# A change to a kernel

A Trainium2 kernel in raw Bass. Each change is traced through the code before it is run; then its result is given, and at the end why.

## The inputs

From the reference program:

~~~python
D_MODEL = 1024
BATCH = 1
SEQ = 512
DEPTH = 2
HEAD_DIM_ATTN = 64
N_HEADS_SB = 8
N_HEADS_DIL = 8
WIDTH_SB = N_HEADS_SB * HEAD_DIM_ATTN
WIDTH_DIL = N_HEADS_DIL * HEAD_DIM_ATTN
ATTN_WIDTH = WIDTH_SB + WIDTH_DIL
DIL_CONFIGS = ((128, 1), (512, 4), (2048, 16))
Q_BLOCK = 128
NUM_BUCKETS = 32
MAX_DISTANCE = 2048
N_HEADS_MLSTM = 8
HEAD_DIM_MLSTM = D_MODEL // N_HEADS_MLSTM
MLSTM_WIDTH = N_HEADS_MLSTM * HEAD_DIM_MLSTM
MLSTM_CHUNK = 128
CONV_WIDTH = 4
FORGET_BIAS_LO = 3.0
FORGET_BIAS_HI = 6.0
D_FF = 2816
N_EVEN = (DEPTH + 1) // 2
N_ODD = DEPTH // 2
EPS = 1e-6
RMS_EPS = 1e-6
LN_EPS = 1e-5
MIX_WIDTH = D_MODEL
POOL_WIDTH = MIX_WIDTH // 2
POOL_WINDOWS = (2, 4, 8, 16)
POOL_GROUPS = len(POOL_WINDOWS)
POOL_GROUP_DIM = POOL_WIDTH // POOL_GROUPS
SSM_WIDTH = MIX_WIDTH - POOL_WIDTH
SSM_GROUP_DIM = 16
SSM_GROUPS = SSM_WIDTH // SSM_GROUP_DIM
SSM_STATE = 64
DT_MIN = 0.001
DT_MAX = 0.1
CONV_CHANNELS = D_MODEL
CONV_KERNEL = 31
N_EVEN_2 = (DEPTH + 1) // 2
def setup_inputs(seed=0):
    out = dict(first_inputs(seed))
    for name, value in second_inputs(seed + 1).items():
        if name != "x":
            out[name + "_2"] = value
    return out
def setup_inputs(seed=0):
    import zlib
    import numpy as np
    out = dict(_drawn_inputs(seed))
    spreads = {}
    factors = {'mlstm_head_g': 21.919,
     'even_norm_2': 3.741,
     'pool_scale_2': 7.115,
     'ssm_log_dt_2': 41.688,
     'ssm_a_re_2': 64.0,
     'ssm_a_im_2': 37.752,
     'ssm_b_re_2': 55.376,
     'ssm_b_im_2': 50.432,
     'ssm_c_re_2': 54.648,
     'ssm_c_im_2': 51.72,
     'odd_norm_2': 4.361,
     'conv_b_2': 22.722,
     'conv_ln_g_2': 18.569,
     'conv_ln_b_2': 51.012}
    for name, (base, spread) in spreads.items():
        noise = np.random.default_rng([zlib.crc32(name.encode()), seed]).standard_normal(out[name].shape)
        drawn = base * np.exp(spread * noise) if base else spread * noise
        out[name] = jnp.asarray(drawn.astype(out[name].dtype))
    for name, factor in factors.items():
        out[name] = (out[name] * factor).astype(out[name].dtype)
    return out
~~~

## The kernel

This version passes the check below. Parts that the changes do not touch are left out, as marked.

~~~python
from contextlib import ExitStack
import numpy as np
import concourse.bass as bass
from concourse import mybir
F32 = mybir.dt.float32
F32R = mybir.dt.float32r
ALU = mybir.AluOpType
ACT = mybir.ActivationFunctionType
AX = mybir.AxisListType
P = 128
T = 512
D = 1024
KD = D // P
FF = 2816
KF = FF // P
DN = (8, 8, 6)
NB_BUCKETS = 32
RING = 4
SLOT = KD * P
HEADS = 8
EPS_RMS = 1e-6
EPS_LN = 1e-5
CONV_K = 31
PAD = CONV_K - 1
POOL_TAPS = 7
MCONV_K = 4
NSTATE_T = 16
TWO_PI = 6.2831845
ROUND = 12582912.0
NEG = -1e30
STRIP_W = 5 * P
OFF = (0, 512, 896, 1152)
PACKED = 1280
SECTIONS = []
for _name, _kinds in (("ffn0", "f"), ("attn", "a"), ("ffn1", "f"), ("ffn2", "f"), ("mlstm", "m"),
                      ("ffn3", "f"), ("even", "e"), ("odd", "o")):
    SECTIONS += {
# ... lines 38 to 43 left out
BLK, TILE = {}, {}
_b = _t = 0
for _name, _n in SECTIONS:
    BLK[_name], TILE[_name] = _b, _t
    _b += _n
    _t += KD if _name.endswith(("dn", "glu")) else _n
NBLK = dict(SECTIONS)
BLOCKS = _b
SPLIT = {}
_c = 0
for _name, _n in (("ffn0", 8), ("attn", 8), ("ffn1", 8), ("ffn2", 8), ("mlstm", 8), ("ffn3", 8), ("even", 8),
                  ("glu", 4), ("even.y", 8), ("odd", 8), ("odd.y", 8), ("final", 8)):
    SPLIT[_name] = _c
    _c += _n
TNO = {}
_c = 0
for _name, _n in SPLIT.items():
    TNO[_name] = _c
    _c += 0 if _name.startswith("ffn") else 4 if _name == "glu" else 8
NORMS = ["ffn0.pre", "ffn0.post", "attn.pre", "attn.post", "ffn1.pre", "ffn1.post", "ffn2.pre", "ffn2.post",
         "mlstm.pre", "mlstm.post", "ffn3.pre", "ffn3.post", "even.pre", "odd.pre", "odd.ln", "final"]
ACC = {n: i for i, n in enumerate(n for n in NORMS if n != "odd.ln")}
ACC_STEPS = KD + 1
PRE = [n for n in NORMS if not n.endswith(("post", "ln"))]
VEC = {}
# ... lines 69 to 74 left out
NVEC = _c
GCOL = {"ffn0.pre": 0, "ffn0.post": 8, "attn.pre": 16, "attn.post": 24, "ffn1.pre": 32, "ffn1.post": 40,
        "ffn2.pre": 48, "ffn2.post": 56, "mlstm.pre": 64, "mlstm.post": 72, "ffn3.pre": 80, "ffn3.post": 88,
        "even.pre": VEC["even_norm"], "odd.pre": VEC["odd_norm"], "final": VEC["final_norm"]}
C_ID, C_TRI, C_ONE, C_INV = 0, P, 2 * P, 3 * P
NCONST = C_INV + 64
def skewed(scratch):
    w = HEADS * STRIP_W
    return bass.AP(tensor=scratch.tensor, offset=scratch.offset + P - 1,
                   ap=[[w - 1, P], [STRIP_W, HEADS], [1, T]])
def build(nc, x_in, weights, vecs, consts, rel_bias, buckets, w_gates, pool_w, bst, cst, scratch, out):
    ctx = ExitStack()
    with ctx:
        def sem(name):
            return ctx.enter_context(nc.semaphore(name))
        def chunks(ap, n=None):
            return ap.rearrange("p (a n) -> p a n", n=n or T)
        def at(buf, i):
            return buf[:, bass.ds(i, 1), :].rearrange("p a n -> p (a n)")
        base = (nc.sbuf_base + 31) // 32 * 32
        X, XH, XL, HF, MIX = 0, 4096, 8192, 12288, 16384
        RAW = MIX + 24576
        WH, WL = RAW + RING * SLOT, RAW + RING * SLOT + 2 * SLOT
        REST = WL + 2 * SLOT
        def place(name, col, cols, dtype=F32):
            return nc.alloc_sbuf_tensor_at(name + "_sb", [P, cols], dtype, offset=base + 4 * col)
# ... lines 101 to 108 left out
        mix = place("mix", MIX, 24576)
        hh = chunks(place("hh", MIX, KF * T, F32R)[:, :])
        hl = chunks(place("hl", MIX + KF * T, KF * T, F32R)[:, :])
        raw = chunks(place("raw", RAW, RING * SLOT)[:, :], SLOT)
        wh = chunks(place("wh", WH, 2 * SLOT, F32R)[:, :], SLOT)
        wl = chunks(place("wl", WL, 2 * SLOT, F32R)[:, :], SLOT)
        wh_f, hh_f = wh.bitcast(F32), hh.bitcast(F32)
        rest = [REST]
        def sb(name, cols):
            rest[0] += cols
            return place(name, rest[0] - cols, cols)
# ... lines 120 to 124 left out
        small = sb("small", 320)
        wg = sb("wg", KD * 2 * HEADS)
        pw = sb("pw", T)
        sg = hf[:, 0:2, :]
# ... lines 129 to 134 left out
        def region(start, n):
            return mix[:, start:start + n]
# ... lines 137 to 139 left out
        vd = chunks(region(10240, 4 * T))
        strip = chunks(region(12288, HEADS * T))
        mqk = chunks(region(0, 16 * T))
        mv = region(8192, 4 * D).rearrange("p (a n) -> p a n", n=D)
# ... lines 144 to 151 left out
        banks = ctx.enter_context(nc.psum_tensor("banks", [P, 8, T], F32))
# ... lines 153 to 173 left out
        prep = sem("prep")
        prep_act = sem("prep_act")
        prep_pe = sem("prep_pe")
        strip_line = sem("strip_line")
# ... lines 178 to 275 left out
        POSTS = ["ffn0", "attn", "ffn1", "ffn2", "mlstm", "ffn3"]
        FREE0 = 4
        def g_of(name, c):
            col = GCOL[name] + c
            return vec[:, col:col + 1]
        def high_part(act, name, s, k=0):
            if isinstance(k, int) and BLK[name] + k + s + 2 >= BLOCKS:
                return
            act.wait_ge(w_loaded[(s + 2) % RING], 16 * (BLK[name] // RING + (s + 2) // RING + 1) + 4 * k)
            act.wait_ge(blocks_done, BLK[name] + s + 1 + k)
            act.activation(wh[:, s % 2, :], raw[:, (s + 2) % RING, :], ACT.Copy).then_inc(w_hi, 1)
        def low_part(pool, name, s, k=0):
            if isinstance(k, int) and BLK[name] + k + s + 2 >= BLOCKS:
                return
            pool.wait_ge(w_hi, BLK[name] + s + 3 + k)
            pool.tensor_tensor(wl[:, s % 2, :], raw[:, (s + 2) % RING, :], wh_f[:, s % 2, :],
                               ALU.subtract).then_inc(w_split, 1)
        def first_parts(eng, low):
            for s in range(2):
                if low:
                    eng.wait_ge(w_hi, s + 1)
                    eng.tensor_tensor(wl[:, s, :], raw[:, s, :], wh_f[:, s, :], ALU.subtract).then_inc(w_split, 1)
                else:
                    eng.wait_ge(w_loaded[s], 16)
                    eng.activation(wh[:, s, :], raw[:, s, :], ACT.Copy).then_inc(w_hi, 1)
        def low_parts(pool, name):
            with pool.Fori(0, NBLK[name] // 4) as i:
                for s in range(4):
                    low_part(pool, name, s, 4 * i)
        def split_high(act, key, n=KD, src=None, order=None):
            for j in range(n):
                c = order[j] if order else j
                act.wait_ge(t_ready, TNO[key] + j + 1)
                act.activation(xh[:, c, :], (hf if src is None else src)[:, c, :], ACT.Copy).then_inc(hi_ready, 1)
        def split_low(pool, key, n=KD, src=None, order=None):
            for j in range(n):
                c = order[j] if order else j
                pool.wait_ge(hi_ready, SPLIT[key] + j + 1)
                pool.tensor_tensor(xl[:, c, :], (hf if src is None else src)[:, c, :], xh_f[:, c, :],
                                   ALU.subtract).then_inc(xn_ready, 1)
        DT, XR, PHI, R_, EM, SER, MASK, E1, SI, S2, CO, NR, NI, KRE, KIM, DEN, TA, TB = range(0, 288, 16)
        NMX, LSUM, RL = 288, 296, 304
        def col(c, n=16):
            return small[:, c:c + n]
        lines = region(0, HEADS * STRIP_W).rearrange("p (h n) -> p h n", n=STRIP_W)
        bk = region(5120, 640)
        rb = region(5760, 8)
        rb8 = region(5768, 1024).rearrange("p (h n) -> p h n", n=P)
        LB = NB_BUCKETS + 1
        def prep_tensor(pe):
            pe.wait_ge(prep, 2)
            for hh in range(HEADS):
                if hh >= 2:
                    pe.wait_ge(prep_act, hh - 1)
                for half in range(2):
                    last = pe.matmul(banks[:, 2 * (hh % 2) + half, 0:320], rb8[0:LB, hh, :],
                                     bk[0:LB, 320 * half:320 * half + 320], start=True, stop=True)
                last.then_inc(prep_pe, 1)
        def prep_scalar(act):
            act.dma_start(bk[0:LB, :], buckets).then_inc(strip_line, 16)
            act.dma_start(rb[0:NB_BUCKETS, :], rel_bias).then_inc(strip_line, 16)
            act.dma_start(wg[:, :], w_gates).then_inc(strip_line, 16)
            act.dma_start(pw[:, :], pool_w).then_inc(strip_line, 16)
            first_parts(act, False)
            act.wait_ge(in_loaded, 48)
            act.activation(std[:, 0:1], vec[:, 0:1], ACT.Copy).then_inc(a_w, 1)
            act.activation(std[:, 1:2], vec[:, 0:1], ACT.Copy).then_inc(a_oev, 1)
            act.activation(std[:, 2:3], vec[:, 0:1], ACT.Copy).then_inc(a_oev2, 1)
            act.activation(std[:, 3:4], vec[:, 0:1], ACT.Copy).then_inc(a_tc, 1)
            act.activation(std[:, 4:5], vec[:, 0:1], ACT.Copy).then_inc(m_ebc, 1)
            act.activation(std[:, 5:6], vec[:, 0:1], ACT.Copy).then_inc(m_sqr, 1)
            act.activation(std[:, 6:7], vec[:, 0:1], ACT.Copy).then_inc(s_buc, 1)
            for hh in range(HEADS):
                act.wait_ge(prep_pe, hh + 1)
                act.activation(lines[:, hh, :].rearrange("p (a n) -> p a n", a=2),
                               banks[:, 2 * (hh % 2):2 * (hh % 2) + 2, 0:320], ACT.Copy).then_inc(prep_act, 1)
            act.wait_ge(prep_act, HEADS)
            act.dma_start(scratch, region(0, HEADS * STRIP_W)).then_inc(strip_out, 16)
            act.activation(col(DT), vec[:, VEC["log_dt"]:VEC["log_dt"] + 16], ACT.Exp).then_inc(prep_exp, 1)
            act.wait_ge(strip_out, 16)
            act.wait_ge(prep_x, 1)
            act.activation(col(E1), col(XR), ACT.Exp).then_inc(prep_exp, 1)
            act.activation(col(SI), col(PHI), ACT.Sin, scale=TWO_PI).then_inc(prep_exp, 1)
            act.activation(col(S2), col(PHI), ACT.Sin, scale=TWO_PI / 2).then_inc(prep_exp, 1)
        def prep_vector(dve):
            chain = [0]
            def link(ins):
                chain[0] += 1
                ins.then_inc(prep, 1)
                dve.wait_ge(prep, chain[0])
            link(dve.memset(rb[NB_BUCKETS:LB, :], 1.0))
            dve.wait_ge(strip_line, 64)
            link(dve.tensor_copy(rb8[0:LB, :, :], rb[0:LB, :].unsqueeze(2).to_broadcast([LB, HEADS, P])))
            dve.memset(eps[:, 0:1], EPS_RMS)
            dve.memset(eps[:, 1:2], EPS_LN)
            dve.memset(negones[:, :], -1.0).then_inc(tiles_freed, FREE0)
            dve.memset(rstd[:, 0:1], 0.0).then_inc(a_sadd, 2)
            dve.memset(rstd[:, 1:2], 0.0).then_inc(m_dm, 1)
            dve.memset(rstd[:, 2:3], 0.0).then_inc(m_p, 1)
            dve.memset(rstd[:, 3:4], 0.0).then_inc(m_dn, 1)
            dve.memset(rstd[:, 4:5], 0.0).then_inc(m_hid, 2)
            dve.memset(rstd[:, 5:6], 0.0).then_inc(s_rot, 2)
            dve.memset(rstd[:, 7:8], 0.0).then_inc(a_t, 2)
            dve.memset(rstd[:, 8:9], 0.0).then_inc(conv_act, 2)
            dve.memset(rstd[:, 11:12], 0.0).then_inc(h_lo, 2)
            dve.memset(rstd[:, 12:13], 0.0).then_inc(tap_sum, 1)
            dve.memset(rstd[:, 9:10], 0.0).then_inc(s_pr, 4)
            dve.memset(rstd[:, 10:11], 0.0).then_inc(s_ym, 2)
            dve.memset(rstd[:, 6:7], 0.0).then_inc(s_ych, 1)
            dve.wait_ge(in_loaded, 48)
            for c in (8, 40, 56, 88):
                dve.tensor_scalar(vec[:, c:c + 8], vec[:, c:c + 8], 0.5, None, ALU.mult).then_inc(halved, 1)
            dve.wait_ge(halved, 4)
            are, aim = (vec[:, VEC[n]:VEC[n] + 16] for n in ("a_re", "a_im"))
            tt = dve.tensor_tensor
            ts = dve.tensor_scalar
            dve.wait_ge(prep_exp, 1)
            link(tt(col(XR), are, col(DT), ALU.mult))
            link(tt(col(TA), aim, col(DT), ALU.mult))
            link(ts(col(TA), col(TA), float(1 / (2 * np.pi)), None, ALU.mult))
            link(ts(col(TB), col(TA), ROUND, ROUND, ALU.add, ALU.subtract))
            tt(col(PHI), col(TA), col(TB), ALU.subtract).then_inc(prep_x, 1)
            dve.wait_ge(prep_x, 1)
            link(ts(col(TA), col(XR), 0.5, -0.5, ALU.min, ALU.max))
            link(dve.memset(col(SER), 1.0))
            for k in range(9, 1, -1):
                link(dve.scalar_tensor_tensor(col(SER), col(SER), 1.0 / k, col(TA), ALU.mult, ALU.mult))
                link(ts(col(SER), col(SER), 1.0, None, ALU.add))
            link(tt(col(SER), col(SER), col(TA), ALU.mult))
            link(tt(col(MASK), col(TA), col(XR), ALU.is_equal))
            link(tt(col(SER), col(SER), col(MASK), ALU.mult))
            link(ts(col(MASK), col(MASK), -1.0, 1.0, ALU.mult, ALU.add))
# ... lines 408 to 429 left out
        def evac(eng, name, n, fn):
            with eng.Fori(0, n // 4) as i:
                for m in range(4):
                    high_part(eng, name, m, 4 * i)
                    fn(i, m).then_inc(tiles_freed, 1)
# ... lines 435 to 442 left out
        def zcols(kb):
            return (banks[:, 0, :], banks[:, 1, 0:384], banks[:, 2, 0:256], banks[:, 2, 256:384])[kb]
        def packed(buf, kb):
            return buf[:, OFF[kb]:OFF[kb] + T - P * kb]
        def two(buf):
            return buf[:, 0:T], buf[:, T:PACKED].rearrange("p (a n) -> p a n", a=2)
        def attention_in_scalar(act):
            for c in range(16):
                high_part(act, "attn.qk", c % 4, c - c % 4)
                act.activation(qkT[:, c, :], lin[c % 4], ACT.Copy,
                               scale=0.125 if c // 4 % 2 == 0 else 1.0).then_inc(tiles_freed, 1)
            for half, dst in enumerate((va, vd)):
                for s in range(4):
                    high_part(act, "attn.v", s, 4 * half)
                for t in range(4):
                    act.activation(dst[:, t, :], lin[t], ACT.Copy).then_inc(tiles_freed, 1)
# ... lines 459 to 476 left out
                    def scores(qb):
                        pe.wait_ge(a_sadd, 4 * u + qb + 1)
                        pe.matmul(banks[:, 3 + qb % 2, 0:P * (qb + 1)], qdp[rows, P * qb:P * (qb + 1)],
                                  kdp[rows, 0:P * (qb + 1)], start=True, stop=True).then_inc(a_s, 1)
                    def turn(qb):
                        pe.wait_ge(a_p, 4 * u + qb + 1)
                        pe.wait_ge(a_tc, 4 * u + qb + 1)
                        for kb in range(qb + 1):
                            last = pe.transpose(banks[:, 5, P * kb:P * (kb + 1)],
                                                ssb[qb % 2][:, P * kb:P * (kb + 1)], ident)
                        last.then_inc(a_t, 1)
# ... lines 488 to 535 left out
                    def exps(qb):
                        act.wait_ge(a_mx, 4 * u + qb + 1)
                        n = P * (qb + 1)
                        act.activation(ssb[qb % 2][:, 0:n], ssb[qb % 2][:, 0:n], ACT.Exp,
                                       bias=small[:, NMX + qb:NMX + qb + 1],
                                       accum_out=small[:, LSUM + qb:LSUM + qb + 1]).then_inc(a_exp, 1)
                    def copy_turned(qb):
                        act.wait_ge(a_t, 4 * u + qb + 3)
                        for kb in range(qb + 1):
                            o = OFF[kb] + P * (qb - kb)
                            last = act.activation(pT[e][:, o:o + P], banks[:, 5, P * kb:P * (kb + 1)], ACT.Copy)
                        last.then_inc(a_tc, 1)
# ... lines 548 to 569 left out
        def attention_vector(dve):
            dve.wait_ge(strip_in, 16)
            dve.wait_ge(tiles_freed, FREE0 + TILE["attn.v"] + 8)
            with dve.Fori(0, 4) as i:
                dve.tensor_copy(qp, at(qkT, i))
                dve.tensor_copy(kp, at(qkT, i + 4))
                dve.tensor_copy(qdp, at(qkT, i + 8))
                dve.tensor_copy(kdp, at(qkT, i + 12)).then_inc(a_staged, 1)
                dve.tensor_copy(vp.rearrange("p (a n) -> p a n", a=4), va[:, :, bass.ds(P * i, P)])
                dve.tensor_copy(vdp.rearrange("p (a n) -> p a n", a=4),
                                vd[:, :, bass.ds(P * i, P)]).then_inc(a_vst, 1)
                for e in range(2):
                    u = 2 * i + e
                    def add_bias(qb):
                        n = P * (qb + 1)
                        dve.wait_ge(a_s, 4 * u + qb + 1)
                        dve.wait_ge(a_t, 4 * u + qb + 1)
                        dve.tensor_tensor(ssb[qb % 2][:, 0:n], banks[:, 3 + qb % 2, 0:n],
                                          strip[:, bass.ds(u, 1), T - n:T].rearrange("p a n -> p (a n)"),
                                          ALU.add).then_inc(a_sadd, 1)
                        dve.wait_ge(a_sadd, 4 * u + qb + 3)
                        dve.tensor_reduce(small[:, NMX + qb:NMX + qb + 1], ssb[qb % 2][:, 0:n], AX.X, ALU.max,
                                          negate=True).then_inc(a_mx, 1)
                    def normalise(qb):
                        n = P * (qb + 1)
                        dve.wait_ge(a_exp, 4 * u + qb + 1)
                        dve.reciprocal(small[:, RL + qb:RL + qb + 1],
                                       small[:, LSUM + qb:LSUM + qb + 1]).then_inc(a_rl, 1)
                        dve.wait_ge(a_rl, 4 * u + qb + 1)
                        dve.tensor_scalar(ssb[qb % 2][:, 0:n], ssb[qb % 2][:, 0:n],
                                          small[:, RL + qb:RL + qb + 1], None, ALU.mult).then_inc(a_p, 1)
                    add_bias(0)
                    dve.wait_ge(a_ln, u + 1)
                    dve.scalar_tensor_tensor(two(sp_[e])[0], Z01, 0.0, two(ab[e])[0], ALU.max, ALU.add)
                    dve.scalar_tensor_tensor(two(sp_[e])[1], Z23, 0.0, two(ab[e])[1], ALU.max,
                                             ALU.add).then_inc(a_spr, 1)
                    add_bias(1)
                    normalise(0)
                    normalise(1)
                    add_bias(2)
                    normalise(2)
                    add_bias(3)
                    normalise(3)
                for o, ev in ((0, a_oev), (1, a_oev2)):
                    dve.wait_ge(a_oh, 2 * i + o + 1)
                    dve.tensor_tensor(at(xl, i + 4 * o), banks[:, 6 + o, :], at(xh_f, i + 4 * o),
                                      ALU.subtract).then_inc(ev, 1)
        c_row, m_row, e_row = (region(16384 + T * j, T)[0:HEADS, :] for j in range(3))
        i_row, f_row, cum, one_row = (region(17920 + T * j, T)[0:HEADS, :] for j in range(4))
        dm = [region(17920 + PACKED * e, PACKED) for e in range(2)]
        pm = dm
# ... lines 621 to 624 left out
        cbuf = [hf[:, j, :] for j in range(2)]
        ms_sel = [hf_f[0:HEADS, P * e:P * (e + 1)] for e in range(2)]
        ccols_f = hf_f[:, 256:288]
        ccols = ccols_f.rearrange("p (s h) -> p s h", h=HEADS)
        ms_c = [hf_f[:, 288 + 4 * e:292 + 4 * e] for e in range(2)]
        ms_g = [hf_f[:, 296 + e:297 + e] for e in range(2)]
        dn = [hf[:, 2 + e, :] for e in range(2)]
        fac = [hf[:, 4 + e, :] for e in range(2)]
        def gates_tensor(pe):
            pe.wait_ge(strip_line, 64)
            for g in range(2):
                for k in range(KD):
                    if g == 0:
                        pe.wait_ge(t_ready, TNO["mlstm"] + k + 1)
                    last = pe.matmul(banks[0:HEADS, 4 + g, :], wg[:, 2 * HEADS * k + HEADS * g:
                                                                 2 * HEADS * k + HEADS * (g + 1)],
                                     hf[:, k, :], start=(k == 0), stop=(k == KD - 1))
            last.then_inc(g_pe, 1)
        def mlstm_tensor(pe):
            pe.wait_ge(g_rows, 1)
            for s in range(4):
                last = pe.transpose(banks[:, 6, HEADS * s:HEADS * (s + 1)], c_row[:, P * s:P * (s + 1)],
                                    ident[0:HEADS, 0:HEADS])
            last.then_inc(g_pe, 1)
            pe.wait_ge(g_cols, 1)
# ... lines 650 to 686 left out
        def mlstm_scalar(act):
# ... lines 688 to 695 left out
            with act.Fori(0, 4) as i:
                for m in range(4):
                    high_part(act, "mlstm.qk", m, 4 * i)
                    act.wait_ge(tiles_freed, FREE0 + TILE["mlstm.qk"] + 4 * i + m + 1)
                    act.activation(at(mqk, 4 * i + m), cbuf[m % 2], ACT.Silu).then_inc(conv_act, 1)
            for half in range(2):
                for s in range(4):
                    high_part(act, "mlstm.v", s, 4 * half)
                for t in range(4):
                    act.activation(mv[:, t, T * half:T * (half + 1)], lin[t], ACT.Copy).then_inc(tiles_freed, 1)
            evac(act, "mlstm.o", 8, lambda i, m: act.activation(at(sigo, 4 * i + m), lin[m], ACT.Sigmoid))
            with act.Fori(0, 4) as i:
                for e in range(2):
# ... lines 709 to 731 left out
        def mlstm_vector(dve):
            tt, ts, stt = dve.tensor_tensor, dve.tensor_scalar, dve.scalar_tensor_tensor
            chain = [0]
            def link(ins):
                chain[0] += 1
                ins.then_inc(g_chain, 1)
                dve.wait_ge(g_chain, chain[0])
            dve.wait_ge(g_pe, 1)
            dve.memset(one_row, 1.0)
            link(ts(i_row, banks[0:HEADS, 4, :], vec[0:HEADS, VEC["b_i"]:VEC["b_i"] + 1], None, ALU.add))
            ts(f_row, banks[0:HEADS, 5, :], vec[0:HEADS, VEC["b_f"]:VEC["b_f"] + 1], None,
               ALU.add).then_inc(g_vec, 1)
# ... lines 744 to 753 left out
            with dve.Fori(0, 4) as i:
                for m in range(4):
# ... lines 756 to 760 left out
                    for tap in (2, 1, 0):
                        d = 3 - tap
                        dve.wait_ge(conv_v, 12 * i + 3 * m + d)
                        last = stt(c[:, d:T], lin[m][:, 0:T - d], w(tap), c[:, d:T], ALU.mult, ALU.add)
                        last.then_inc(conv_v if tap > 0 else tiles_freed, 1)
            dve.wait_ge(g_pe, 2)
            dve.tensor_copy(ccols_f, banks[:, 6, 0:32]).then_inc(g_cols, 1)
# ... lines 768 to 826 left out
        def tables_pool(pool):
            pool.wait_ge(e_bb, 8)
            pool.iota(iota_t, [[1, T]], base=0, channel_multiplier=0,
                      allow_small_or_imprecise_dtypes=True).then_inc(iota_ready, 1)
# ... lines 831 to 844 left out
        def tables_scalar(act, n):
            act.wait_ge(tab, n + 1)
            act.activation(at(sinT, n), at(sinT, n), ACT.Sin, scale=TWO_PI)
            act.activation(at(cosT, n), at(cosT, n), ACT.Sin, scale=TWO_PI).then_inc(tab_act, 1)
# ... lines 849 to 865 left out
        Y_ORDER = (4, 5, 6, 7, 0, 1, 2, 3)
# ... lines 867 to 872 left out
            def drive(c, j):
                n = 4 * c + j
                rows = slice(32 * j, 32 * j + 32)
                if j == 0:
                    pe.wait_ge(s_staged, c + 1)
                pe.wait_ge(s_buc, n + 1)
                for q in range(2):
                    last = pe.matmul(banks[:, 4 + q, :], bts[q][rows, :], ucs[rows, :], start=True, stop=True)
                last.then_inc(s_bu, 1)
# ... lines 882 to 894 left out
            def input_chunk(c, last=False):
                for j in range(3):
                    drive(c, j + 1)
                    read_out(c, j)
                if not last:
                    drive(c + 1, 0)
                read_out(c, 3)
# ... lines 902 to 932 left out
            def take(c, j):
                n = 4 * c + j
                act.wait_ge(s_bu, n + 1)
                act.wait_ge(s_rot, n + 1)
                act.activation(br[j % 2], banks[:, 4, :], ACT.Copy)
                act.activation(bi[j % 2], banks[:, 5, :], ACT.Copy).then_inc(s_buc, 1)
# ... lines 939 to 963 left out
        def residual(dve, name):
            with dve.Fori(0, 2) as i:
                for m in range(4):
                    dve.wait_ge(blocks_done, BLK[name] + 4 * i + m + 1)
                    dve.tensor_tensor(at(x, 4 * i + m), at(x, 4 * i + m), lin[m], ALU.add).then_inc(tiles_freed, 1)
# ... lines 969 to 971 left out
            def v3(ap):
                return ap.rearrange("p (a n) -> p a n", a=NSTATE_T)
            def gain(c):
                return col(c).unsqueeze(2).to_broadcast([P, NSTATE_T, 32])
# ... lines 976 to 986 left out
            def add_skip(c):
                dve.wait_ge(s_ym, 8 * c + 10)
                stt(at(uin, c), at(uin, c), vec[:, bass.ds(c + VEC["ssm_d"], 1)], banks[:, 6, :],
                    ALU.mult, ALU.add).then_inc(s_ych, 1)
# ... lines 991 to 1078 left out
        def odd_tensor(pe):
            for c in range(KD):
                pe.wait_ge(o_conv, c + 1)
                last = pe.matmul(banks[:, 6, :], ones, cc[:, c, :], start=(c == 0), stop=(c == KD - 1))
            last.then_inc(o_sum, 1)
            sumsq_of(pe, squares, 64)
# ... lines 1085 to 1116 left out
        def odd_vector(dve):
# ... lines 1118 to 1121 left out
            with dve.Fori(0, 4) as i:
# ... lines 1123 to 1125 left out
                for tap in range(own):
                    for s in range(2):
                        w = vec[:, bass.ds(2 * CONV_K * i + (cw + CONV_K * s + tap), 1)]
                        if tap == 0:
                            dve.wait_ge(g_mul, 2 * i + s + 1)
                            ts(cs_[s], gs[s][:, 0:T], w, vec[:, bass.ds(2 * i + (VEC["conv_b"] + s), 1)],
                               ALU.mult, ALU.add).then_inc(o_v, 1)
                        else:
                            dve.wait_ge(o_v, 2 * own * i + 2 * (tap - 1) + s + 2)
                            stt(cs_[s], gs[s][:, tap:tap + T], w, cs_[s], ALU.mult, ALU.add).then_inc(o_v, 1)
# ... lines 1136 to 1151 left out
            residual(dve, "odd.out")
        def take_std(act, name):
            n = norm_no[name]
            which = 1 if name == "odd.ln" else 0
            act.wait_ge(sumsq_ready, n + 1)
            act.activation(std[:, :], ps_n, ACT.Sqrt, bias=eps[:, which:which + 1],
                           scale=1.0 / D).then_inc(std_ready, 1)
        def norm_stats(dve, name):
            n = norm_no[name]
            dve.wait_ge(std_ready, n + 1)
            dve.reciprocal(rstd[:, :], std[:, :]).then_inc(rstd_ready, 1)
            dve.wait_ge(rstd_ready, n + 1)
        def acc_start(dve, name):
            dve.memset(acc[:, :], 0.0).then_inc(acc_ready, 1)
        def acc_add(dve, name, chunk, k):
            dve.wait_ge(acc_ready, ACC_STEPS * ACC[name] + 1 + k)
            dve.tensor_tensor(acc[:, :], acc[:, :], chunk, ALU.add).then_inc(acc_ready, 1)
        def sum_acc(pe, name):
            pe.wait_ge(acc_ready, ACC_STEPS * (ACC[name] + 1))
            if norm_no[name] > 0:
                pe.wait_ge(std_ready, norm_no[name])
            pe.matmul(ps_n, ones, acc[:, :], start=True, stop=True).then_inc(sumsq_ready, 1)
        def sumsq_of(pe, signal, base, buf=sq):
            for c in range(KD):
                pe.wait_ge(signal, base + c + 1)
                last = pe.matmul(ps_n, ones, buf[:, c, :], start=(c == 0), stop=(c == KD - 1))
            last.then_inc(sumsq_ready, 1)
        def product3(pe, dst, q, t, in_hi, in_lo, first, last):
            cols = slice(t * P, (t + 1) * P)
            pe.matmul(dst, wh[:, q, cols], in_hi, start=first, stop=False)
            pe.matmul(dst, wl[:, q, cols], in_hi, start=False, stop=False)
            return pe.matmul(dst, wh[:, q, cols], in_lo, start=False, stop=last)
        def block_mm(pe, dst, q, hi, lo, n=KD, k0=0, total=KD):
            for k in range(n):
                last = product3(pe, dst, q, k, hi[:, k0 + k, :], lo[:, k0 + k, :], k0 + k == 0,
                                k0 + k == total - 1)
            last.then_inc(blocks_done, 1)
        block = ctx.enter_context(nc.Block())
        @block.sync
        def _(sp):
            for dst, src in ((cst_sb[:, :], consts), (vec[:, :], vecs), (x, x_in)):
                sp.dma_start(dst, src).then_inc(in_loaded, 16)
            def load(i, s):
                sp.dma_start(raw[:, s, :], weights[bass.ds(4 * i + s, 1)].rearrange("b p n -> (b p) n")
                             ).then_inc(w_loaded[s], 16)
# ... lines 1197 to 1206 left out
        def _(pe):
            def first_pair(name, key, order=range(KD)):
                pe.wait_ge(tiles_freed, FREE0 + TILE[name])
                pe.wait_ge(w_split, BLK[name] + 2)
                for j, k in enumerate(order):
                    pe.wait_ge(xn_ready, SPLIT[key] + j + 1)
                    for s in range(2):
                        last = product3(pe, lin[s], s, k, xh[:, k, :], xl[:, k, :], j == 0, j == KD - 1)
                        if j == KD - 1:
                            last.then_inc(blocks_done, 1)
            def linear(name, key=None, order=range(KD)):
                if key:
                    first_pair(name, key, order)
                    for s in (2, 3):
                        pe.wait_ge(w_split, BLK[name] + s + 1)
                        block_mm(pe, lin[s], s % 2, xh, xl)
                with pe.Fori(1 if key else 0, NBLK[name] // 4) as i:
                    for s in range(4):
                        pe.wait_ge(w_split, BLK[name] + s + 1 + 4 * i)
                        pe.wait_ge(tiles_freed, FREE0 + TILE[name] + 4 * i + s - 3)
                        block_mm(pe, lin[s], s % 2, xh, xl)
            def token_major(name):
                for half in range(2):
                    pe.wait_ge(tiles_freed, FREE0 + TILE[name] + 4 * half)
                    for b in range(4):
                        pe.wait_ge(w_split, BLK[name] + 4 * half + b + 1)
                        for kk in range(2):
                            k = 2 * b + kk
# ... lines 1235 to 1242 left out
            def ffn(name, idx):
                gu, dn_ = name + ".gu", name + ".dn"
                first_pair(gu, name)
                for s in (2, 3):
                    pe.wait_ge(w_split, BLK[gu] + s + 1)
                    block_mm(pe, lin[s], s % 2, xh, xl)
                    if s == 2:
                        sum_acc(pe, name + ".pre")
                with pe.Fori(1, KF // 2) as i:
                    for s in range(4):
                        pe.wait_ge(w_split, BLK[gu] + s + 1 + 4 * i)
                        if s % 2 == 0:
                            pe.wait_ge(tiles_freed, FREE0 + TILE[gu] + 4 * i + s - 2)
                        block_mm(pe, lin[s], s % 2, xh, xl)
                pe.wait_ge(h_lo, 2 + KF * idx + 16)
                with pe.Fori(0, 2) as i:
                    for m in range(4):
                        pe.wait_ge(tiles_freed, FREE0 + TILE[dn_] + 4 * i + m - 3)
                        k0 = 0
                        for j, n in enumerate(DN):
                            pe.wait_ge(w_split, BLK[dn_] + 3 * m + j + 1 + 12 * i)
                            if j == 2 and m == 0:
                                pe.wait_ge(h_lo, 2 + KF * (idx + 1))
                            block_mm(pe, lin[m], (3 * m + j) % 2, hh, hl, n=n, k0=k0, total=KF)
                            k0 += n
                sum_acc(pe, name + ".post")
            pe.wait_ge(in_loaded, 48)
            prep_tensor(pe)
            ffn("ffn0", 0)
            sum_acc(pe, "attn.pre")
            linear("attn.qk", "attn")
# ... lines 1274 to 1300 left out
        def _(act):
            def square_x(u, ffn_name=None):
                for c in range(KD):
                    if u == 0:
                        act.wait_ge(in_loaded, 48)
                    elif u <= 6:
                        act.wait_ge(x_ready, 8 * (u - 1) + c + 1)
                    else:
                        act.wait_ge(tiles_freed, FREE0 + TILE[("even.out", "odd.out")[u - 7]] + c + 1)
                    if ffn_name:
                        act.activation(xh[:, c, :], x[:, c, :], ACT.Copy,
                                       scale=g_of(ffn_name + ".pre", c)).then_inc(hi_ready, 1)
                    act.activation(hf[:, c, :], x[:, c, :], ACT.Square).then_inc(squares, 1)
            def branch_out(name):
                per = NBLK[name] // KD
                dst = sq if per > 1 else mix_sq
                with act.Fori(0, 2) as i:
                    for m in range(4):
                        for j in range(per):
                            high_part(act, name, per * m + j, 4 * per * i)
                        act.activation(at(dst, 4 * i + m), lin[m], ACT.Square).then_inc(branch_sq, 1)
                        act.activation(at(hf, 4 * i + m), lin[m], ACT.Copy).then_inc(tiles_freed, 1)
            def ffn(name, idx):
                gu = name + ".gu"
                def silu(i, s):
                    act.wait_ge(gate_scaled, KF * idx + 2 * i + s + 1)
                    act.activation(sg[:, s, :], sg[:, s, :], ACT.Silu).then_inc(gate_act, 1)
                def hidden_high(i, s):
                    act.wait_ge(tiles_freed, FREE0 + TILE[gu] + 4 * i + 2 * s + 2)
                    act.activation(at(hh, 2 * i + s), ht[:, s, :], ACT.Copy).then_inc(h_hi, 1)
                for s in range(2):
                    high_part(act, gu, s)
                take_std(act, name + ".pre")
                high_part(act, gu, 2)
                silu(0, 0)
                hidden_high(0, 0)
                silu(0, 1)
                high_part(act, gu, 3)
                hidden_high(0, 1)
                with act.Fori(1, KF // 2) as i:
                    for s in range(2):
                        high_part(act, gu, 2 * s, 4 * i)
                        silu(i, s)
                        high_part(act, gu, 2 * s + 1, 4 * i)
                        hidden_high(i, s)
                branch_out(name + ".dn")
                take_std(act, name + ".post")
            prep_scalar(act)
            square_x(0, "ffn0")
            ffn("ffn0", 0)
            square_x(1)
            take_std(act, "attn.pre")
            split_high(act, "attn")
            attention_in_scalar(act)
            attention_scalar(act)
            branch_out("attn.out")
            take_std(act, "attn.post")
            square_x(2, "ffn1")
            ffn("ffn1", 1)
            square_x(3, "ffn2")
            ffn("ffn2", 2)
            square_x(4)
            take_std(act, "mlstm.pre")
            split_high(act, "mlstm")
            mlstm_scalar(act)
            branch_out("mlstm.out")
            take_std(act, "mlstm.post")
            square_x(5, "ffn3")
            ffn("ffn3", 3)
            square_x(6)
            take_std(act, "even.pre")
            split_high(act, "even")
            even_scalar(act)
            square_x(7)
            take_std(act, "odd.pre")
            split_high(act, "odd")
            odd_scalar(act)
            square_x(8)
            take_std(act, "final")
        @block.vector
        def _(dve):
            def add_square(name, c):
                if c == 0:
                    acc_start(dve, name)
                dve.wait_ge(squares, 8 * pre_no[name] + (8 if name == "final" else 0) + c + 1)
                acc_add(dve, name, hf[:, c, :], c)
            def sum_squares(name):
                for c in range(KD):
                    add_square(name, c)
                norm_stats(dve, name)
            def branch_squares(name):
                buf = sq if name.startswith("ffn") else mix_sq
                acc_start(dve, name + ".post")
                base = 8 * POSTS.index(name)
                with dve.Fori(0, 2) as i:
                    for m in range(4):
                        dve.wait_ge(branch_sq, base + 4 * i + m + 1)
                        acc_add(dve, name + ".post", at(buf, 4 * i + m), 4 * i + m)
            def pre(name, summed=False):
                if summed:
                    norm_stats(dve, name)
                else:
                    sum_squares(name)
                for c in range(KD):
                    dve.scalar_tensor_tensor(hf[:, c, :], x[:, c, :], g_of(name, c), rstd[:, :],
                                             ALU.mult, ALU.mult).then_inc(t_ready, 1)
            LAG = 3
            def low_x(dve, name, c):
                dve.wait_ge(hi_ready, SPLIT[name] + c + 1)
                dve.scalar_tensor_tensor(xl[:, c, :], x[:, c, :], g_of(name + ".pre", c), xh_f[:, c, :],
                                         ALU.mult, ALU.subtract).then_inc(xn_ready, 1)
            def post(name, next_ffn=None, next_mixer=None):
                branch_squares(name)
                norm_stats(dve, name + ".post")
                n = 8 * POSTS.index(name)
                for c in range(KD + LAG):
                    if c < KD:
                        dve.scalar_tensor_tensor(hf[:, c, :], hf[:, c, :], g_of(name + ".post", c), rstd[:, :],
                                                 ALU.mult, ALU.mult).then_inc(scaled, 1)
                    if next_ffn and c >= LAG:
                        low_x(dve, next_ffn, c - LAG)
                    if next_mixer and c >= LAG:
                        add_square(next_mixer + ".pre", c - LAG)
            def ffn(name, idx, next_ffn=None, next_mixer=None):
                sum_squares(name + ".pre")
                gu, dn = name + ".gu", name + ".dn"
                with dve.Fori(0, KF // 2) as i:
                    for s in range(2):
                        n = 2 * i + (KF * idx + s)
                        dve.wait_ge(blocks_done, BLK[gu] + 4 * i + 2 * s + 1)
                        dve.wait_ge(tiles_freed, FREE0 + TILE[gu] + 4 * i + 2 * s - 2)
                        dve.tensor_tensor(sg[:, s, :], lin[2 * s], rstd[:, :], ALU.mult).then_inc(gate_scaled, 1)
                        dve.wait_ge(blocks_done, BLK[gu] + 4 * i + 2 * s + 2)
                        dve.wait_ge(h_lo, n + 1)
                        dve.tensor_tensor(ht[:, s, :], lin[2 * s + 1], rstd[:, :], ALU.mult).then_inc(up_scaled, 1)
                        dve.wait_ge(gate_act, n + 1)
                        dve.wait_ge(up_scaled, n + 1)
                        dve.tensor_tensor(ht[:, s, :], ht[:, s, :], sg[:, s, :], ALU.mult).then_inc(tiles_freed, 2)
                post(name, next_ffn, next_mixer)
            prep_vector(dve)
            for c in range(KD):
                low_x(dve, "ffn0", c)
            ffn("ffn0", 0, next_mixer="attn")
            pre("attn.pre", True)
            attention_vector(dve)
            post("attn", "ffn1")
            ffn("ffn1", 1, "ffn2")
            ffn("ffn2", 2, next_mixer="mlstm")
            pre("mlstm.pre", True)
            mlstm_vector(dve)
            post("mlstm", "ffn3")
            ffn("ffn3", 3, next_mixer="even")
            pre("even.pre", True)
            even_vector(dve)
            pre("odd.pre")
            odd_vector(dve)
            pre("final")
        @block.gpsimd
        def _(pool):
            def update(name):
                n = 8 * POSTS.index(name)
                for c in range(KD):
                    pool.wait_ge(scaled, n + c + 1)
                    pool.tensor_tensor(x[:, c, :], x[:, c, :], hf[:, c, :], ALU.add).then_inc(x_ready, 1)
            def ffn(name, idx):
                gu = name + ".gu"
                def hidden_low(i, s):
                    pool.wait_ge(h_hi, KF * idx + 2 * i + s + 1)
                    pool.sem_inc(pool_turn, 1)
                    pool.tensor_tensor(at(hl, 2 * i + s), ht[:, s, :], at(hh_f, 2 * i + s),
                                       ALU.subtract).then_inc(h_lo, 1)
                for s in range(3):
                    low_part(pool, gu, s)
                hidden_low(0, 0)
                low_part(pool, gu, 3)
                hidden_low(0, 1)
                with pool.Fori(1, KF // 2) as i:
                    for s in range(2):
                        low_part(pool, gu, 2 * s, 4 * i)
                        low_part(pool, gu, 2 * s + 1, 4 * i)
                        hidden_low(i, s)
                low_parts(pool, name + ".dn")
                update(name)
            first_parts(pool, True)
            ffn("ffn0", 0)
            pool.wait_ge(blocks_done, BLK["attn.qk"])
            pool.dma_start(strip, skewed(scratch)).then_inc(strip_in, 16)
# ... lines 1488 to 1501 left out
            def gated(i, s):
                pool.wait_ge(tiles_freed, FREE0 + TILE["odd.in"] + 4 * i + 2 * s + 2)
                pool.sem_inc(pool_turn, 1)
                g = gpad[:, bass.ds(2 * i + s, 1), PAD:PAD + T].rearrange("p a n -> p (a n)")
                pool.tensor_tensor(g, g, at(sig_o, 2 * i + s), ALU.mult).then_inc(g_mul, 1)
            with pool.Fori(0, 4) as i:
                for s in range(2):
# ... lines 1509 to 1512 left out
                    for j in range(1, POOL_TAPS):
# ... lines 1514 to 1516 left out
                        pool.sem_inc(pool_turn, 1)
                        pool.tensor_tensor(a, taps[0] if j == 1 else a, taps[j],
                                           ALU.add).then_inc(tap_sum, 2 if j == POOL_TAPS - 1 else 1)
            with pool.Fori(4, 6) as i:
                for s in range(4):
# ... lines 1522 to 1525 left out
def bucket(d):
    if d < 16:
        return d
    return min(16 + int(np.log(d / 16) / np.log(2048 / 16) * 16), NB_BUCKETS - 1)
def bias_columns():
    table = np.zeros((NB_BUCKETS + 1, STRIP_W), np.float32)
    for c in range(STRIP_W):
        d = T - 1 - c
        count = 0 if d < 0 else (d <= 128) + (d % 4 == 0) + (d % 16 == 0)
        if d >= 0:
            table[bucket(d), c] = 1.0
        table[NB_BUCKETS, c] = np.log(count) if count else NEG
    return table
def constants():
    c = np.zeros((P, NCONST), np.float32)
    c[:, C_ID:C_ID + P] = np.eye(P)
    c[:, C_TRI:C_TRI + P] = -np.tril(np.ones((P, P)))
    c[:, C_ONE:C_ONE + P] = 1.0
    for g, w in enumerate((2, 4, 8, 16)):
        c[:, C_INV + 16 * g:C_INV + 16 * (g + 1)] = 1.0 / np.minimum(np.arange(1, 17), w)
    return c
def kernel(**inputs):
# ... lines 1548 to 1550 left out
    def blocks(w):
        k, n = w.shape
        return w.reshape(k // P, P, n // P, P).transpose(2, 1, 0, 3).reshape(n // P, P, k)
    def row_blocks(w):
        return w.reshape(4, 2, P, T).transpose(0, 2, 1, 3).reshape(4, P, 2 * T)
    def pairs(u, v):
        return np.stack([u, v], 1).reshape(-1, *u.shape[1:])
    def ffn(layer, j):
        w8.append(pairs(blocks(a["ffn_w_gate"][layer, j]), blocks(a["ffn_w_up"][layer, j])))
        down = np.zeros((KD, P, len(DN) * SLOT), np.float32)
        down[:, :, 0:FF] = blocks(a["ffn_w_down"][layer, j])
        w8.append(down.reshape(KD, P, len(DN), SLOT).transpose(0, 2, 1, 3).reshape(-1, P, SLOT))
# ... lines 1563 to 1592 left out
    def per_channel(v):
        return v.reshape(-1, P).T
    def per_state(v):
        return np.broadcast_to(v.reshape(32, -1), (32, 64)).reshape(NSTATE_T, P).T
    vecs = np.zeros((P, NVEC), np.float32)
    for name, v in (("norm_g", per_channel(a["norm_g"])), ("even_norm", per_channel(a["even_norm_2"])),
# ... lines 1599 to 1606 left out
        vecs[:, VEC[name]:VEC[name] + v.shape[1]] = v
    vecs[0:HEADS, VEC["b_i"]] = a["mlstm_b_gates"][0, 0:HEADS]
    vecs[0:HEADS, VEC["b_f"]] = a["mlstm_b_gates"][0, HEADS:]
    def diagonal(v):
        out = np.zeros((NSTATE_T, 2, 64, 2, 16), np.float32)
        v = v.reshape(NSTATE_T, 2, 64, 16)
        out[:, 0, :, 0] = v[:, 0]
        out[:, 1, :, 1] = v[:, 1]
        return out.reshape(NSTATE_T, P, 32).transpose(1, 0, 2).reshape(P, 512)
# ... lines 1616 to 1625 left out
    args = [nc.dram_tensor(k, v.shape, F32, kind="ExternalInput").ap() for k, v in arrays.items()]
    scratch = nc.dram_tensor("scratch", (P, HEADS * STRIP_W), F32, kind="Internal").ap()
    out = nc.dram_tensor("out", (P, KD, T), F32, kind="ExternalOutput").ap()
# ... lines 1629 to 1632 left out
~~~

## The check

Each version is built for the chip and then run in the instruction-level simulator with its race detector on. The run must end, and the outputs must be finite and agree with the reference within bounds. A version can fail by a data race, a semaphore race, a deadlock, NaN or inf, wrong values, a read of memory that it has not written, or a refusal by the build. The simulator fills memory that was never written with NaN and refuses most reads of bytes that still belong to an earlier tile.

## Change 1, to the kernel above

~~~diff
--- before.py
+++ after.py
@@ -331,7 +331,7 @@
                     last = pe.matmul(banks[:, 2 * (hh % 2) + half, 0:320], rb8[0:LB, hh, :],
                                      bk[0:LB, 320 * half:320 * half + 320], start=True, stop=True)
                 last.then_inc(prep_pe, 1)
-        def prep_scalar(act):
+        def prep_scalar(act, split_x):
             act.dma_start(bk[0:LB, :], buckets).then_inc(strip_line, 16)
             act.dma_start(rb[0:NB_BUCKETS, :], rel_bias).then_inc(strip_line, 16)
             act.dma_start(wg[:, :], w_gates).then_inc(strip_line, 16)
@@ -345,6 +345,7 @@
             act.activation(std[:, 4:5], vec[:, 0:1], ACT.Copy).then_inc(m_ebc, 1)
             act.activation(std[:, 5:6], vec[:, 0:1], ACT.Copy).then_inc(m_sqr, 1)
             act.activation(std[:, 6:7], vec[:, 0:1], ACT.Copy).then_inc(s_buc, 1)
+            split_x()
             for hh in range(HEADS):
                 act.wait_ge(prep_pe, hh + 1)
                 act.activation(lines[:, hh, :].rearrange("p (a n) -> p a n", a=2),
@@ -357,7 +358,7 @@
             act.activation(col(E1), col(XR), ACT.Exp).then_inc(prep_exp, 1)
             act.activation(col(SI), col(PHI), ACT.Sin, scale=TWO_PI).then_inc(prep_exp, 1)
             act.activation(col(S2), col(PHI), ACT.Sin, scale=TWO_PI / 2).then_inc(prep_exp, 1)
-        def prep_vector(dve):
+        def prep_vector(dve, split_x):
             chain = [0]
             def link(ins):
                 chain[0] += 1
@@ -383,6 +384,7 @@
             dve.memset(rstd[:, 10:11], 0.0).then_inc(s_ym, 2)
             dve.memset(rstd[:, 6:7], 0.0).then_inc(s_ych, 1)
             dve.wait_ge(in_loaded, 48)
+            split_x()
             for c in (8, 40, 56, 88):
                 dve.tensor_scalar(vec[:, c:c + 8], vec[:, c:c + 8], 0.5, None, ALU.mult).then_inc(halved, 1)
             dve.wait_ge(halved, 4)
@@ -1345,8 +1347,7 @@
                         hidden_high(i, s)
                 branch_out(name + ".dn")
                 take_std(act, name + ".post")
-            prep_scalar(act)
-            square_x(0, "ffn0")
+            prep_scalar(act, lambda: square_x(0, "ffn0"))
             ffn("ffn0", 0)
             square_x(1)
             take_std(act, "attn.pre")
@@ -1437,9 +1438,10 @@
                         dve.wait_ge(up_scaled, n + 1)
                         dve.tensor_tensor(ht[:, s, :], ht[:, s, :], sg[:, s, :], ALU.mult).then_inc(tiles_freed, 2)
                 post(name, next_ffn, next_mixer)
-            prep_vector(dve)
-            for c in range(KD):
-                low_x(dve, "ffn0", c)
+            def split_x():
+                for c in range(KD):
+                    low_x(dve, "ffn0", c)
+            prep_vector(dve, split_x)
             ffn("ffn0", 0, next_mixer="attn")
             pre("attn.pre", True)
             attention_vector(dve)
~~~

### Trace

1. Hunks, in the diff's order.
 - `prep_scalar(act, split_x)`: a new parameter only.
 - Scalar call of `split_x()` before the eight copies of `lines`. It runs `square_x(0, "ffn0")`, which touches `x`, `vec` columns 0 to 7, `xh`, `hf`, `hi_ready` and `squares`.
 - `prep_vector(dve, split_x)`: a new parameter only.
 - Vector call of `split_x()` after `dve.wait_ge(in_loaded, 48)` and before the halving of `vec`. It runs eight `low_x`, touching `x`, `vec`, `xh_f`, `xl`, `hi_ready` and `xn_ready`.
 - The scalar call site drops `square_x(0, "ffn0")` after `prep_scalar` and passes it as a lambda.
 - The vector call site wraps the loop of `low_x` in a function and passes that.

2. Scalar side: are the inputs there when `square_x(0)` runs early? It waits for `in_loaded` 48 at each `c`, and 48 is the total of three loads (`consts`, `vecs`, `x_in`) at 16 each. The scale is `g_of("ffn0.pre", c)`, `vec` columns 0 to 7. Vector later halves columns 8-15, 40-47, 56-63 and 88-95, so no column is both read here and halved. Closed by `for c in (8, 40, 56, 88)`.

3. Do the early writes land on bytes that the preparation uses? `xh` starts at column 4096, `xl` at 8192 and `hf` at 12288, each of 4096 columns. `lines`, `bk`, `rb` and `rb8` lie in `mix`, which starts at 16384. The last `hf` column is 16383, so nothing overlaps there. `small` and `wg` lie past `REST`. Closed by `X, XH, XL, HF, MIX = 0, 4096, 8192, 12288, 16384`.

4. Vector side: what does `low_x` wait for? `SPLIT["ffn0"]` is 0, so it waits for `hi_ready` 1 to 8, each incremented by the activation that writes `xh[:, c, :]`. Scalar does nothing else on `hi_ready` before that. The values are the same as before the change.

5. Is there a cycle? Scalar reaches `split_x` after its four DMA issues, `first_parts` (waits on `w_loaded`), and the dummy activations (wait on `in_loaded`). None of those comes from Vector. Tensor's `prep_tensor` needs `prep` 2, which comes from the first two `link` calls, the memset of `rb` and the copy to `rb8`; both precede the new `split_x` on Vector. Vector's `strip_line` 64 is met by scalar DMAs issued before scalar's `split_x`. So no wait closes a loop: Vector waits for Scalar's split, and Scalar's split does not wait for Vector. The count in `chain` is unaffected, since `low_x` increments `xn_ready`, not `prep`.

6. Which orders did the old position give? In the old code `xn_ready` rose only after `prep_vector`. That function contains `dve.wait_ge(prep_exp, 1)`, and `prep_exp` is first incremented by scalar's `Exp`, which follows `act.wait_ge(prep_act, HEADS)`. So the old `xn_ready` 1 implied that all eight copies out of the PSUM banks had completed. The old `hi_ready` also came after `prep_scalar`. In the new code `xn_ready` 1 needs only `hi_ready` 1, which precedes the copies. The question is whether Tensor depended on this.

7. Tensor by hand. `prep_tensor` uses banks `2 * (hh % 2) + half`:
 - `hh` 0: banks 0, 1; no wait on `prep_act`.
 - `hh` 1: banks 2, 3.
 - `hh` 2: banks 0, 1 after `prep_act` 1.
 - `hh` 6: banks 0, 1 after `prep_act` 5; then `prep_pe` 7.
 - `hh` 7: banks 2, 3 after `prep_act` 6; then `prep_pe` 8.
 When Tensor leaves `prep_tensor`, it knows of `prep_act` 6, the copies of `hh` 0 to 5. Nothing there says that the copy of `hh` 6 out of banks 0 and 1, or of `hh` 7 out of banks 2 and 3, has finished.

8. Next on Tensor is `ffn("ffn0", 0)`, whose `first_pair` waits three times:
 - `tiles_freed` at `FREE0 + TILE["ffn0.gu"]` = 4 + 0 = 4. The memset of `negones` gives `FREE0` at once, before Vector's split.
 - `w_split` at 2, from Pool's `first_parts`, which needs `w_hi` 2 from Scalar's `first_parts`, ahead of the copies.
 - `xn_ready` at `j + 1`, from Vector's `low_x`, now ahead of the copies as step 6 found.
 None of the three follows `prep_act` 7. Then `product3(pe, lin[s], ...)` runs for `s` 0 and 1 with `start` at `j == 0`.

9. Which banks are `lin[0]` and `lin[1]`? The definition is in left-out lines. Printed use narrows it: `lin` has four entries; in the mLSTM section the gates write banks 4 and 5 and the transposes bank 6 beside the `lin` traffic, and `drive` uses 4 and 5. Four tiles of one bank each cannot fit outside banks 0 to 3 without these: only bank 7 would remain. So banks 0 to 3 are the reading that fits, with `lin[0]` and `lin[1]` as banks 0 and 1.

10. The collision followed. Scalar, for `hh` 6, waits for `prep_pe` 7 and reads `banks[:, 0:2, 0:320]`, incrementing `prep_act` to 7. Tensor, after the `hh` 7 products, issues `first_pair` writes with `start=True` into bank 0 and bank 1. The two are on different engines, cover all 128 partitions, and overlap in columns 0 to 319. The only semaphore between them, `prep_act`, was last awaited by Tensor at 6. By then scalar's split lies wholly before the first copy, so `hi_ready` 8 holds and Vector's `low_x` can finish while Scalar makes its copies; nothing delays Tensor. The Trainium skill's PSUM page says that a TensorE write and a ScalarE read of one bank and quadrant at once raise a collision and that hardware does not arbitrate; the order must come from a semaphore. None is there.

11. Do later tiles share the fault? `lin[2]` needs `w_split` 3, so `w_hi` 3, which comes from `high_part` on Scalar in `ffn`, after `prep_scalar` has ended with its `prep_act` 8 wait. So bank 2 and 3 writes are ordered after the copy of `hh` 7. The hole is banks 0 and 1 against the copy of `hh` 6.

12. Remaining places: Vector's `sum_squares("ffn0.pre")` waits on `squares` and runs after `prep_vector`. Its reads of `hf` are ordered as before. Partly hidden lines of `prep_vector` come after the moved call, and Tensor does not wait on them in `first_pair`.

13. Weighing. The operands, bytes and counts all hold, and no deadlock appears. What was lost is the indirect guard from the copies to the first matmuls of `ffn0`. The forecast is a race in PSUM banks 0 and 1 between Scalar's copy of head 6 and `first_pair`, met before any wrong value could reach the output. The one inference is the placement of `lin`.

Verdict before the run: it fails with a data race (chance of passing: 6 in 100).

### Result

The version failed with a data race.

~~~text
PsumBankConflict: PSUM bank conflict (core 0): Activation READ(banks) and the earlier PE WRITE(banks) both use PSUM bank 0, partitions 0-31, and nothing orders them: the earlier instruction is PE instruction #30 and engine Activation is only synchronized with PE instructions through #14.
Prior Instruction I-172 :  PE Matmult out=[dt.float32@banks_set:[[4096, 128], [1, 512]]] in=[dt.float32r@xh_sb_50_set+1024:[[4096, 128], [1, 512]], dt.float32r@wl_sb_59_set+256:[[2048, 128], [1, 128]]] start_tensor_calc=False stop_tensor_calc=False tile_size=(128, 128) tile_position=(0, 0) 
Current Instruction I-5230 : ACT Activation wait:S[prep_pe]>=7 out=[dt.float32@mix_sb_54_set+3840:[[24576, 128], [1, 640]]] in=[dt.float32@banks_set:[[4096, 128], [512, 2], [1, 320]], 0, 1, 0] func=ActivationFunctionType.Copy  update:S[prep_act]++1
~~~

## Trying a fix

Step 10 found this fault: `mix_sb` offset 3840 is 6 × 640, head 6's copy; its `prep_pe` 7 covers PE #14. PE #30 is the product with `wl[:, 0, 256:384]` and `xh[:, 2, :]`. Tensor needs all copies counted, so it must wait for `prep_act` 8 before leaving `prep_tensor`.

~~~diff
--- before.py
+++ after.py
@@ -332,4 +332,5 @@
                                      bk[0:LB, 320 * half:320 * half + 320], start=True, stop=True)
                 last.then_inc(prep_pe, 1)
+            pe.wait_ge(prep_act, HEADS)
         def prep_scalar(act, split_x):
             act.dma_start(bk[0:LB, :], buckets).then_inc(strip_line, 16)
~~~

The wait puts every product of `ffn0` after the copies of heads 6 and 7, so banks 0 to 3 are free. Scalar's copies need only `prep_pe` up to 8, issued before the wait, and its early split needs nothing from Tensor, so no cycle forms. `prep_act` ends at exactly 8. The early split stays on both engines. The remaining risk is an order lost in left-out lines, which the first message may have hidden. Chance of passing: 91 in 100.

The patched version passed the check.

The run confirms that a wait at the end of `prep_tensor` cures the race with the early split kept on both engines; the patched version was not run on a chip. "it must wait for `prep_act` 8" is too strong: by steps 7 and 11, 7 covers banks 0 and 1, and `w_split` 3 orders the later tiles. No run tried 7. Given up is the overlap of `ffn0`'s first products with the copy of head 7, which reads banks 2 and 3; their overlap with the copy of head 6 was the fault itself.

## Why change 1 failed

The rule comes from the PSUM page of the Trainium skill and from the message: two engines that access one bank and quadrant need a semaphore between them. Before the change the chain `prep_act` 8, `prep_exp`, `xn_ready` gave that order, and `hi_ready` also rose only after the copies. On a chip the same page reports a hardware error and wrong data for the reader; here a product may also overwrite the biases before they are copied.

The trace in hindsight. Steps 6 to 8 and 10 decided it: `prep_act` is awaited only to 6, while `xn_ready` no longer follows the copies. Step 9 placed `lin[0]` and `lin[1]` in banks 0 and 1 by inference from left-out lines. The message's output at offset 0 of `banks` settles bank 0 for `lin[0]`; bank 1 for `lin[1]` stays likely. Step 11's account, that the third tile waits on `w_split` 3 (the fourth, behind it, on 4) and so on Scalar's code after `prep_scalar`, agrees with the printed lines. No run isolates it, since the wait for `prep_act` 8 in the patched version orders those tiles as well.

To carry over. When work is moved ahead of other work on the same engine, list what its semaphores had implied to later engines about PSUM banks, and check that the remaining waits, directly or through a chain, still order every two accesses by different engines to one bank and quadrant.
